# A change to a kernel

A Trainium2 kernel in raw Bass. Each change is traced through the code before it is run; then its result is given, and at the end why.

## The inputs

From the reference program:

~~~python
D_MODEL = 1024
BATCH = 1
SEQ = 512
DEPTH = 2
N_MIXERS = 2
EXPAND = 2
D_INNER = EXPAND * D_MODEL
HEAD_SIZE = 64
N_HEADS = D_INNER // HEAD_SIZE
LORA_DECAY = 64
LORA_A = 64
LORA_V = 32
N_LERP = 6
CONV_WIDTH = 3
N_RWKV = (DEPTH + 1) // 2
N_CONV = DEPTH // 2
RMS_EPS = 1e-6
GN_EPS = 64e-5
L2_EPS = 1e-12
DEPTH_2 = 1
CHUNK = 64
Q_BLOCK = 128
MIX = D_MODEL
W_LRU = MIX // 2
LRU_BLOCKS = 8
LRU_BW = W_LRU // LRU_BLOCKS
LRU_C = 8.0
CONV_A = 4
SB_HEADS = 4
SB_DH = MIX // 4 // SB_HEADS
SB_W = SB_HEADS * SB_DH
DF_HEADS = 4
DF_DV = MIX // 4 // DF_HEADS
DF_DQK = DF_DV // 2
DF_W = DF_HEADS * DF_DV
D_FF = ((8 * D_MODEL // 3 + 255) // 256) * 256
CONV_FF = 3
EPS = 1e-6
IN_SIZES = [W_LRU, W_LRU, SB_W, SB_W, SB_W, DF_W, DF_W, DF_W]
P_IN = sum(IN_SIZES)
_drawn_inputs = setup_inputs
def setup_inputs(seed=0):
    out = dict(first_inputs(seed))
    for name, value in second_inputs(seed + 1).items():
        if name != "x":
            out[name + "_2"] = value
    return out
def setup_inputs(seed=0):
    import zlib
    import numpy as np
    out = dict(_drawn_inputs(seed))
    spreads = {}
    factors = {'a_w1': 3.423,
     'a_w2': 3.43,
     'a_lnw': 3.863,
     'a_lnb': 3.524,
     'norm1_g_2': 3.2,
     'conv_a_b_2': 8.134,
     'b_rgate_2': 34.947,
     'b_igate_2': 32.836,
     'lam_k1_2': 8.0,
     'subln_g_2': 27.882,
     'norm2_g_2': 11.216,
     'conv_ff_b_2': 23.057,
     'final_g_2': 22.881}
    for name, (base, spread) in spreads.items():
        noise = np.random.default_rng([zlib.crc32(name.encode()), seed]).standard_normal(out[name].shape)
        drawn = base * np.exp(spread * noise) if base else spread * noise
        out[name] = __import__('jax').numpy.asarray(drawn.astype(out[name].dtype))
    for name, factor in factors.items():
        out[name] = (out[name] * factor).astype(out[name].dtype)
    return out
~~~

## The kernel

This version passes the check below. Parts that the changes do not touch are left out, as marked.

~~~python
from contextlib import ExitStack
import numpy as np
import concourse.bass as bass
from concourse import mybir
ALU = mybir.AluOpType
ACT = mybir.ActivationFunctionType
AX_X = mybir.AxisListType.X
F32 = mybir.dt.float32
F32R = mybir.dt.float32r
P = 128
T = 512
D = 1024
DC = D // P
DI = 2048
IC = DI // P
HD = 64
NCH = T // HD
TB = T // P
LORA = 64
RMS_EPS = 1e-6
GN_EPS = 64e-5
EXP_HALF = 0.6065306597126334
LRU = 512
DFF = 2816
FC = DFF // P
PIN = 2560
IN_ORDER = np.r_[0:1536, 1792:2304, 1536:1792, 2304:2560]
LVL = 6
FAR = 1e30
DIST = [0, 1 * P, 3 * P, 6 * P, 10 * P]
LN2 = 0.6931471805599453
RAW, RING = 2, 4
SPLIT_DONE, LOADED = 6, 8
LAM_INIT = 0.8 - 0.6 * float(np.exp(0.0))
PARAMS = [("a_norm", D), ("a_mu", 6 * D), ("a_w0", DI), ("a_a0", DI), ("a_kk", DI), ("a_ka", DI), ("a_rk", DI),
          ("a_lnw", DI), ("a_lnb", DI), ("b_norm", D), ("b_conv", 3 * DI), ("final_norm", D), ("norm1_g_2", D),
          ("conv_a_w_2", 4 * LRU), ("conv_a_b_2", LRU), ("b_rgate_2", LRU), ("b_igate_2", LRU), ("lru_lambda_2", LRU),
          ("subln_g_2", P),
          ("norm2_g_2", D), ("conv_ff_w_2", 6 * DFF), ("conv_ff_b_2", 2 * DFF), ("final_g_2", D)]
PCOL = {}
_at = 0
for _name, _len in PARAMS:
    PCOL[_name] = _at
    _at += _len // P
NPAR = _at
CONSTS = [("ident", P), ("head_sum", P), ("head_mean", P), ("row_mean", P), ("center", P), ("score_mask", 2 * HD),
          ("level_first", HD), ("level_mask", 5 * HD), ("scan_keep", T), ("eye", HD),
          ("minus_after", P), ("minus_all", P), ("before", P)]
CCOL = {}
# ... lines 50 to 54 left out
def constants():
# ... lines 56 to 63 left out
    put("row_mean", np.full((P, P), 1.0 / D))
# ... lines 65 to 104 left out
def products(pe, out, w_hi, w_lo, x_hi, x_lo, ks, first=True, last=True):
    for n, k in enumerate(ks):
        w = slice(n * P, (n + 1) * P)
        pe.matmul(out, w_hi[:, w], x_hi[:, k, :], start=(first and n == 0), stop=False)
        pe.matmul(out, w_hi[:, w], x_lo[:, k, :], start=False, stop=False)
        m = pe.matmul(out, w_lo[:, w], x_hi[:, k, :], start=False, stop=(last and n == len(ks) - 1))
    return m
def split_lo(dve, lo, full, hi):
    return dve.tensor_tensor(lo, full, hi.bitcast(F32), ALU.subtract)
# ... lines 114 to 117 left out
def program(nc, ins, out):
    with ExitStack() as top:
        def sbt(ctx, name, shape, dt=F32, side="left"):
            return ctx.enter_context(nc.sbuf_tensor(name, shape, dt, side=side))
        def pair(ctx, name, chunks, side="left"):
            return [sbt(ctx, name + part, [P, chunks, T], F32R, side) for part in ("_hi", "_lo")]
        psum = top.enter_context(nc.psum_tensor("bank", [P, 8, T], F32))
        bank = [psum[:, i, :] for i in range(8)]
        con = sbt(top, "con", [P, NCON])
        par = sbt(top, "par", [P, NPAR])
        eps = sbt(top, "eps", [P, 3])
        C = {n: con[:, CCOL[n]:CCOL[n] + k] for n, k in CONSTS}
        V = {n: par[:, PCOL[n]:PCOL[n] + k // P] for n, k in PARAMS}
        K = dict(nc=nc, ins=ins, out=out, bank=bank, psum=psum, C=C, V=V, eps=eps, con=con, par=par, sbt=sbt, pair=pair)
        with ExitStack() as right:
            gate = K["gate"] = sbt(right, "gate", [P, IC, T], side="right")
            K["gate_at"] = nc.sbuf_top
            K["mixpar"] = sbt(right, "mixpar", [P, IC, 8])
            K["dense"] = Sems(nc, right, "dense")
            K["ring_at"] = at = -(-nc.sbuf_base // 32) * 32
            K["ring"] = [nc.alloc_sbuf_tensor_at(n, [P, k, DC * P], d, offset=at + 4 * DC * P * f) for n, k, f, d in
                         (("raw", RAW, 0, F32), ("w_hi", RING, RAW, F32R), ("w_lo", RING, RAW + RING, F32R))]
            K["y"] = [nc.alloc_sbuf_tensor_at(n, [P, IC, T], F32R, offset=a) for n, a in
                      (("y_hi", at + 4 * DC * P * (RAW + 2 * RING)), ("y_lo", K["gate_at"]))]
            out1 = [ins["w_out1"][n, :, k * P:(k + DC) * P] for n in range(DC) for k in range(0, IC, DC)]
            K["out1"] = [out1[0], out1[2], out1[1], out1[3]] + out1[4:]
            with ExitStack() as left:
                K["lerp"] = {n: pair(left, f"lerp_{n}", DC) for n in "kv"}
                K["r_all"] = nc.dram_tensor("r_all", (IC, P, T), F32).ap()
                K["hidden"] = sbt(left, "hidden", [P, T])
                lerp_phase(K)
                rwkv_phase(K)
            dense_phase(K)
def lerp_phase(K):
    nc, ins, bank, C, V = (K[n] for n in ("nc", "ins", "bank", "C", "V"))
    eps, gate, lerp, hidden, mixpar = (K[n] for n in ("eps", "gate", "lerp", "hidden", "mixpar"))
    RING, JOBS = 2, 4
    N = 2 * IC
    with ExitStack() as ctx:
        S = Sems(nc, ctx, "lerp")
        x = K["sbt"](ctx, "x_in", [P, DC, T])
# ... lines 159 to 176 left out
        def _(sp):
            def load(n):
                need(sp, S("wlo"), n - RING + 1)
                sp.dma_start(raw[:, n % RING, :], ins["w_g" if n < IC else "w_r"][n % IC])\
                    .then_inc(S(f"w{n % RING}"), 16)
            for n in range(4):
                two = slice(2 * n, 2 * n + 2)
                sp.dma_start(x[:, two, :], ins["x"][:, two, :]).then_inc(S(f"x{n}"), 16)
            at = CCOL["row_mean"]
            sp.dma_start(K["con"][:, at:at + P], ins["consts"][:, at:at + P]).then_inc(S("row_mean"), 16)
            sp.dma_start(K["par"][:, :], ins["params"]).then_inc(S("param"), 16)
            for n in range(RING):
                load(n)
            sp.dma_start(wl[:, :, :], ins["lora1"][:, :, 0:LORA]).then_inc(S("wl"), 16)
            if at:
                sp.dma_start(K["con"][:, 0:at], ins["consts"][:, 0:at]).then_inc(S("const"), 16)
            sp.dma_start(K["con"][:, at + P:], ins["consts"][:, at + P:]).then_inc(S("const"), 16)
# ... lines 194 to 196 left out
            for n in range(RING, N):
                load(n)
                if n == JOBS:
                    sp.wait_ge(S("hid_mm"), 1)
                    sp.dma_start(wl[:, :, :], ins["lora1"][:, :, LORA:P]).then_inc(S("wl"), 16)
# ... lines 202 to 207 left out
            sp.wait_ge(S("const"), 16 * (1 + (at > 0)))
# ... lines 209 to 224 left out
        def _(act):
# ... lines 226 to 242 left out
            def kept(n, j):
                act.wait_ge(S("norm_out"), j + 1)
                if n == 0:
                    need(act, S("lerp_lo"), j - 1)
                    to = full[:, j % 2, :]
                else:
                    to = tmp[0][:, j, :]
                act.activation(to, h[:, j, :], ACT.Copy, scale=rest[:, n, j:j + 1]).then_inc(S("own" if n == 0 else "own_w"), 1)
# ... lines 251 to 294 left out
        def _(pe):
# ... lines 296 to 298 left out
            def job(n, ks=range(DC)):
                if ks[0] == 0:
                    pe.wait_ge(S("wlo"), n + 1)
# ... lines 302 to 306 left out
                at = n % RING
                m = products(pe, bank[2 + n % JOBS][:, :], w_hi[:, at, ks[0] * P:], w_lo[:, at, ks[0] * P:],
                             x_hi, x_lo, ks, ks[0] == 0, ks[-1] == DC - 1)
                if ks[-1] == DC - 1:
# ... lines 311 to 336 left out
        def _(dve):
# ... lines 338 to 355 left out
            def split(n):
                dve.wait_ge(S("whi"), n + 1)
                split_lo(dve, w_lo[:, n % RING, :], raw[:, n % RING, :], w_hi[:, n % RING, :]).then_inc(S("wlo"), 1)
            def whole(e):
# ... lines 360 to 367 left out
            def lo(e):
                name, j = SPLIT[e]
                dve.wait_ge(S("lerp_hi"), e + 1)
                split_lo(dve, pairs[name][1][:, j, :], full[:, e % 2, :], pairs[name][0][:, j, :])\
# ... lines 372 to 384 left out
            for j in range(DC):
                whole(j)
# ... lines 387 to 396 left out
            for n in range(N):
                if n == IC - 1:
                    for e in (3 * DC, 3 * DC + 1):
                        lo(e)
                        whole(e + 2)
# ... lines 402 to 412 left out
                if JOBS <= n < JOBS + DC:
                    e = DC + 2 * (n - JOBS)
                    whole(e)
                    whole(e + 1)
                    lo(e)
                    lo(e + 1)
                if n == IC - 2:
                    whole(3 * DC)
                    whole(3 * DC + 1)
                if n == IC - 1:
                    for e in range(3 * DC + 2, 4 * DC):
                        lo(e)
                        if e + 2 < 4 * DC:
                            whole(e + 2)
def rwkv_phase(K):
    nc, ins, bank, psum, C, V = (K[n] for n in ("nc", "ins", "bank", "psum", "C", "V"))
    eps, gate, lerp, hidden, mixpar, sbt = (K[n] for n in ("eps", "gate", "lerp", "hidden", "mixpar", "sbt"))
    out_raw, out_hi, out_lo = K["ring"]
    y, D = K["y"], K["dense"]
    with ExitStack() as ctx:
        S = Sems(nc, ctx, "mix")
# ... lines 434 to 437 left out
        rt, bonus = sbt(ctx, "rt", [P, 2, T]), sbt(ctx, "bonus", [P, 2, T])
# ... lines 439 to 448 left out
        inv, low, invT = (sbt(ctx, n, [P, 2, TB, HD]) for n in ("inv", "low", "invT"))
# ... lines 450 to 457 left out
        GK, GV = bank[0:2]
# ... lines 459 to 468 left out
        rows = (slice(0, HD), slice(HD, P))
        heads = lambda at: psum[:, 6:8, at:at + half].rearrange("p h (b t) -> p h b t", t=HD)
# ... lines 471 to 477 left out
        def cols(n):
            return slice(n * HD, (n + 1) * HD)
# ... lines 480 to 482 left out
        def _(sp):
            def load(c, p=None):
                need(sp, S("wlo_k"), c)
                sp.dma_start(raw["k"][:, :], ins["w_k"][c]).then_inc(S("w_k"), 16)
                need(sp, S("lora_mm"), 2 * c)
                sp.dma_start(lora[:, :], ins["lora2"][c]).then_inc(S("w_lora"), 16)
                need(sp, S("wlo_v"), 2 * c)
                sp.dma_start(raw["v"][:, :], ins["w_v"][c]).then_inc(S("w_v"), 16)
# ... lines 491 to 498 left out
            for g in range(LOADED):
                need(sp, D("wlo"), g - RAW + 1)
                sp.dma_start(out_raw[:, g % RAW, :], K["out1"][g]).then_inc(D(f"w{g % RAW}"), 16)
        @block.gpsimd
        def _(pool):
# ... lines 504 to 516 left out
                pool.tensor_scalar(tha[:, :], tha[:, :], 0.5, 0.5, ALU.mult, ALU.add).then_inc(S("a"), 1)
            def chunk_ends(n, p):
                pool.wait_ge(S("exp"), 2 * n + 1)
                need(pool, S("st"), 7 * (n - 1))
                apart(pool)
                pool.tensor_scalar(ends[:, p, :].rearrange("p (n t) -> p n t", t=1), decays[:, :, HD:HD + 1], 1.0, 0.0,
                                   ALU.mult, ALU.add).then_inc(S("ends"), 1)
            def step(c, p=None):
                q = c % 2 if p is None else p
                if not (isinstance(c, int) and c == IC - 1):
                    prepare(c + 1, 1 - q)
                    chunk_ends(c + 1, 1 - q)
            pool.memset(decays[:, :, 0:1], 1.0).then_inc(S("ones"), 1)
# ... lines 530 to 535 stand in the diff
                    .then_inc(D("y1_lo"), 1)
        @block.scalar
        def _(act):
            def tanh_decay(n, q):
                act.wait_ge(S("lora_mm"), 2 * n + 1)
                act.wait_ge(S("chan"), n + 1)
                need(act, S("cum"), n)
                act.activation(ld[:, :], GV[:, :], ACT.Tanh, bias=chan[:, q, 0:1], scale=0.5).then_inc(S("tanh_w"), 1)
            def tanh_rate(n, q):
                act.wait_ge(S("lora_mm"), 2 * n + 2)
                need(act, S("bet"), n)
                act.activation(tha[:, :], GK[:, :], ACT.Tanh, bias=chan[:, q, 1:2], scale=0.5)\
                    .then_inc(S("tanh_a"), 1)
# ... lines 549 to 556 left out
            def keys(n, q):
# ... lines 558 to 567 left out
            def values(n):
                act.wait_ge(S("v_mm"), n + 1)
                need(act, S("bonus"), n)
# ... lines 571 to 601 left out
            def swapped(c, lv):
                if lv == 0:
                    act.wait_ge(S("inv0"), 2 * c + 2)
# ... lines 605 to 613 left out
                y_banks = psum[:, 2:4, 0:half].rearrange("p j (b t) -> p b j t", t=HD)
                act.activation(parity(yc[:, :]), y_banks, ACT.Copy).then_inc(S("y"), 1)
                act.activation(parity(yv[:, :]), y_banks, ACT.Square).then_inc(S("ysq"), 1)
            def out_split(g):
                act.wait_ge(D(f"w{g % RAW}"), 16 * (g // RAW) + 16)
                need(act, D("used"), g - RING + 1)
                act.activation(out_hi[:, g % RING, :], out_raw[:, g % RAW, :], ACT.Copy).then_inc(D("whi"), 1)
            def y_whole(*ks):
                for k in ks:
                    act.wait_ge(S("gated"), k + 1)
                    act.activation(y[0][:, k, :], gate[:, k, :], ACT.Copy).then_inc(D("y1_hi"), 1)
            def step(c, p=None):
# ... lines 626 to 667 stand in the diff
                act.wait_ge(S("tkg_mm"), c + 1)
                for h in range(2):
                    act.activation(NTG[:, :, h, :], X[h][:, :].rearrange("p (b t) -> p b t", t=P), ACT.Copy)\
                        .then_inc(S("tkg"), 1)
                if not last:
                    exps(c + 1)
                if more(c):
                    split(c + 2, "k")
                elif not last:
                    out_split(0)
                else:
                    y_whole(14)
                    out_split(4)
                if not last:
# ... lines 682 to 684 left out
                elif not last:
                    act.wait_ge(S("v_mm"), IC)
                    y_whole(0, 1)
                    out_split(1)
                    y_whole(2, 3, 4)
            split(0, "k")
            split(0, "v")
            keys(0, 0)
            tanh_decay(0, 0)
            tanh_rate(0, 0)
            logs(None, 0)
            roots(None, 0)
            exps(0)
            split(1, "k")
            values(0)
            split(1, "v")
            run(step)(act)
            out_split(5)
            outputs(IC - 1)
            logs(IC - 1, None)
            roots(IC - 1, None)
            y_whole(IC - 1)
        @block.tensor
        def _(pe):
            def dense(n, name, out):
                hi, lo = wts[name]
                for j in range(DC):
                    w = slice(j * P, (j + 1) * P)
                    if j == 0:
                        if name == "k":
                            pe.wait_ge(S("wlo_k"), n + 1)
                            need(pe, S("bonus"), n)
                        else:
                            pe.wait_ge(S("wlo_v"), 2 * n + 2)
                            pe.wait_ge(S("tanh_w"), n + 1)
                            need(pe, S("mv"), 2 * n)
                    pe.matmul(out[:, :], hi[:, w], lerp[name][0][:, j, :], start=(j == 0), stop=False)
                    yield
                    pe.matmul(out[:, :], hi[:, w], lerp[name][1][:, j, :], start=False, stop=False)
                    yield
# ... lines 725 to 727 left out
                    yield
            def low_rank(n):
# ... lines 730 to 733 left out
                for j, to in enumerate((GV, GK)):
                    pe.matmul(to[:, :], lora[rows[j], :], hidden[rows[j], :], start=True, stop=True)\
# ... lines 736 to 756 left out
            def turn(c, k):
# ... lines 758 to 762 left out
                for b in range(TB):
                    tk = slice(b * P, (b + 1) * P)
# ... lines 765 to 778 left out
            def up_products(c, lv):
                pe.wait_ge(S("low"), LV * c + lv + 1)
                pe.wait_ge(S("swap"), 2 * ((LV + 1) * c + lv + 1))
                apart(pe)
                for b in range(TB):
                    for h in range(2):
                        for j in range(2):
                            right = invT[rows[j], 0, b, :] if h == 0 else swapT[rows[1 - j], b, :]
                            m = pe.matmul(X[h][rows[j], cols(TB + b)], low[rows[j ^ h], h, b, :], right,
# ... lines 788 to 802 left out
            def chain(c, i):
                b, j = divmod(i, 2)
                pe.wait_ge(S("st"), 7 * c + i)
                apart(pe)
                if i < NCH - 1:
                    for h in range(2):
                        m = pe.matmul(STATE[j][rows[h], cols(b)], phi[rows[h], i, :],
                                      st[rows[h], i, :], start=False, stop=True, skip_group_check=True)
                    m.then_inc(S("st_mm"), 1)
                if i == 1:
                    pe.wait_ge(S("rh"), c + 1)
                    apart(pe)
                for h in range(2):
                    m = pe.matmul(YS[j][rows[h], cols(b)], st[rows[h], i, :], rh[rows[h], cols(i)],
# ... lines 817 to 844 stand in the diff
            project = projection()
            def step(c, p=None):
                q = c % 2 if p is None else p
                last = isinstance(c, int) and c == IC - 1
                first = isinstance(c, int) and c == 0
                keys = iter(()) if last else dense(c + 1, "k", GK)
                values = iter(()) if last else dense(c + 1, "v", GV)
                def fill(some, k, late=0):
                    for _ in range(late if last else k):
                        next(project if last else some, None)
                def states(i):
                    if not first:
                        chain(c - 1, i)
                pe.wait_ge(S("bet"), c + 1)
                pe.wait_ge(S("kap"), c + 1)
                pe.wait_ge(S("rt"), c + 1)
                need(pe, S("tkg"), 2 * c)
                apart(pe)
                scores(bet, X, q).then_inc(S("la_mm"), 1)
                pe.wait_ge(S("kd"), c + 1)
                need(pe, S("phi"), 2 * c)
# ... lines 866 to 872 stand in the diff
                up_products(c, 0)
                states(2)
                turn(c, 0)
                fill(keys, 3, 3)
                low_products(c, 1)
                states(3)
                fill(keys, 3, 3)
                up_products(c, 1)
                states(4)
                turn(c, 1)
                fill(keys, 1, 3)
                low_products(c, 2)
                states(5)
                fill(keys, 3, 3)
# ... lines 887 to 889 left out
                if not last:
                    low_rank(c + 1)
                else:
                    fill(keys, 0, 3)
# ... lines 894 to 896 left out
                fill(keys, 0, 3)
                up_products(c, 3)
                if not last:
                    key_sums(c + 1)
                else:
                    fill(keys, 0, 3)
# ... lines 903 to 905 left out
                fill(keys, 0, 3)
# ... lines 907 to 915 left out
                fill(values, 2, 3)
                pe.wait_ge(S("mv"), 2 * c + 2)
# ... lines 918 to 927 left out
                fill(values, 12, 9)
# ... lines 929 to 949 left out
                if not last:
                    bonus_sums(c + 1)
                fill(values, 2, 3)
# ... lines 953 to 962 left out
                fill(values, 24)
# ... lines 964 to 979 left out
        def _(dve):
# ... lines 981 to 992 left out
            def split(n, name, part, parts):
                dve.wait_ge(S("whi_" + name), n + 1)
                at = slice(part * DC * P // parts, (part + 1) * DC * P // parts)
                split_lo(dve, wts[name][1][:, at], raw[name][:, at], wts[name][0][:, at])\
# ... lines 997 to 1037 left out
            def bonuses(n, p):
# ... lines 1039 to 1041 left out
                dve.tensor_tensor(bonus[:, p, :], GK[:, :], vT[:, :], ALU.mult).then_inc(S("bonus"), 1)
            def finished(c, p):
# ... lines 1044 to 1046 left out
                dve.wait_ge(S("aff"), c + 1)
                dve.wait_ge(S("bonus"), c + 1)
                dve.scalar_tensor_tensor(out=yv[:, :], in0=yc[:, :], scalar=affine[:, 0:1], in1=bonus[:, p, :],
                                         op0=ALU.mult, op1=ALU.add).then_inc(S("plus"), 1)
                dve.wait_ge(S("plus"), c + 1)
                dve.scalar_tensor_tensor(out=gate[:, c, :], in0=yv[:, :], scalar=affine[:, 1:2], in1=gate[:, c, :],
                                         op0=ALU.add, op1=ALU.mult).then_inc(S("gated"), 1)
            def masked(dst, src, sem):
                dve.tensor_tensor(dst.rearrange("p b k t -> p b (k t)"), pairs(src), over(C["score_mask"], TB),
                                  ALU.mult).then_inc(S(sem), 1)
            def state(c, q, i):
                dve.wait_ge(S("st_mm"), 7 * c + i)
                b, j = divmod(i - 1, 2)
# ... lines 1060 to 1071 stand in the diff
                first = isinstance(c, int) and c == 0
                def states(i):
                    if not first:
                        state(c - 1, 1 - q, i)
                def masked_low(lv):
                    dve.wait_ge(S("low_mm"), LV * c + lv + 1)
                    dve.tensor_tensor(low[:, :, :, :], heads(0), over2(C["level_mask"][:, lv * HD:(lv + 1) * HD]),
                                      ALU.mult).then_inc(S("low"), 1)
                def added(lv):
                    dve.wait_ge(S("up_mm"), LV * c + lv + 1)
                    up = dve.tensor_tensor(invT[:, :, :, :], invT[:, :, :, :], heads(half), ALU.add)
                    if lv < LV - 1:
                        up.then_inc(S("up"), 1)
# ... lines 1085 to 1088 left out
                if not last:
                    channels(c + 1, 1 - q)
                dve.wait_ge(S("la_mm"), c + 1)
                for h in range(2):
                    masked(LA[:, h], X[h][:, :], "la")
                dve.wait_ge(S("la"), 2 * c + 2)
                dve.tensor_tensor(both(invT[:, :, :, :]), LA[:, :, :, 0, :].rearrange("p h b k -> p (h b) k"),
                                  over(C["level_first"], 2 * TB), ALU.mult).then_inc(S("inv0"), 1)
                dve.wait_ge(S("inv0"), 2 * c + 1)
                dve.tensor_tensor(both(invT[:, :, :, :]), both(invT[:, :, :, :]), over(C["eye"], 2 * TB), ALU.add)\
                    .then_inc(S("inv0"), 1)
                dve.wait_ge(S("inv0"), 2 * c + 2)
                dve.transpose(both(inv[:, :, :, :]), both(invT[:, :, :, :])).then_inc(S("inv"), 1)
                dve.wait_ge(S("mk_mm"), c + 1)
                for h in range(2):
# ... lines 1104 to 1109 stand in the diff
                states(4)
# ... lines 1111 to 1117 stand in the diff
                states(6)
# ... lines 1119 to 1128 stand in the diff
                    clamp(c + 1)
                added(4)
                if not last:
                    decay(c + 1)
                    key_factor(c + 1)
                    bonus_products(c + 1, 1 - q)
                    normed(c + 1)
                    rated(c + 1)
                else:
                    out_split(3)
                if not first:
                    affines(c - 1)
                    finished(c - 1, 1 - q)
                dve.wait_ge(S("phi_mm"), c + 1)
                for j in range(2):
                    at = slice(2, 7, 2) if j == 0 else slice(1, 6, 2)
                    dve.tensor_tensor(phi[:, at, :], thin(ROT[j][:, half:T])[:, 1 - j:4 - j, :], over(C["eye"], 3),
# ... lines 1146 to 1150 left out
                if not last:
# ... lines 1152 to 1157 left out
                elif not last:
                    out_split(0)
                if not last:
# ... lines 1161 to 1167 left out
            key_factor(0)
            bonus_products(0, 0)
            normed(0)
            rated(0)
            reads(0, 0)
            removed_keys(0)
            removals(0)
            decayed_keys(0)
            split(1, "k", 0, 1)
            bonuses(0, 0)
            run(step)(dve)
            for i in range(2, NCH):
                state(IC - 1, 1, i)
            affines(IC - 1)
            out_split(4)
            out_split(5)
            finished(IC - 1, 1)
            dve.wait_ge(D("y1_hi"), IC)
            split_lo(dve, y[1][:, IC - 1, :], gate[:, IC - 1, :], y[0][:, IC - 1, :]).then_inc(D("y1_last"), 1)
def inv_count(c, lv):
    return LVL * c + lv + 1
def dense_phase(K):
    nc, ins, out, bank, psum, C, V, sbt, gate, eps = (K[n] for n in ("nc", "ins", "out", "bank", "psum", "C", "V",
                                                                     "sbt", "gate", "eps"))
    LRUCH = 4
    GELU = float(np.sqrt(2.0 / np.pi))
    SB_SCALE, DF_SCALE = 64 ** -0.5, 32 ** -0.5
    SLOPE = [2.0 ** (-8.0 * (n + 1) / 4) for n in range(4)]
    UNITS, AT = [], {}
    def stage(tag, parts):
        AT[tag] = len(UNITS)
        UNITS.extend(parts)
    cut = lambda w, kt: [w[n, :, k * P:min(k + DC, kt) * P] for n in range(DC) for k in range(0, kt, DC)]
    stage("out1", K["out1"])
    stage("conv", [ins["w_conv"][n, j] for n in range(IC) for j in range(4)])
    stage("out2", cut(ins["w_out2"], IC))
# ... lines 1204 to 1221 left out
    stage("in2", [ins["w_in2"][k] for k in HEAD])
    stage("items", [w for kind, n in ITEMS for w in ([ins["w_out3"][n, :, 0:4 * P]] if kind == "o" else
                                                     [ins["w_in2"][k] for k in columns[kind](n)])])
# ... lines 1225 to 1232 left out
    stage("out3", [ins["w_out3"][n, :, 4 * P:DC * P] for n in range(DC)])
    stage("up", [ins["w_up"][n, g] for n in range(FC) for g in range(2)])
    stage("down", cut(ins["w_down"], FC))
    LAST = len(UNITS)
    with ExitStack() as ctx:
        S = K["dense"]
        raw, w_hi, w_lo = K["ring"]
        def place(name, chunks):
            at = -(-nc.sbuf_base // 32) * 32
            return sbt(ctx, name, [P, chunks, T]), at
        def over(name, at, chunk, chunks, dt=F32R):
            return nc.alloc_sbuf_tensor_at(name, [P, chunks, T], dt, offset=at + 4 * T * chunk)
        _, ring_at = place("ring", 2 * (RAW + 2 * RING))
        room, room_at = place("room", 35)
        assert (ring_at, room_at) == (K["ring_at"], K["ring_at"] + 4 * DC * P * (RAW + 2 * RING))
# ... lines 1248 to 1266 left out
        ZAT = [0, 512, 1024, 896]
# ... lines 1268 to 1277 left out
        BANK = (5, 7)
# ... lines 1279 to 1282 left out
        parts = [(over(f"ff_{n}", a, 0, IC), over(f"ff_{n}_end", room_at, c, FC - IC))
                 for n, a, c in (("hi", room_at, IC), ("lo", gate_at, FC))]
        ff = [lambda k, p=p: p[0][:, k, :] if k < IC else p[1][:, k - IC, :] for p in parts]
        rows = (slice(0, HD), slice(HD, P))
        N = lambda i: T - i * P
        of = lambda pair_: lambda k: (pair_[0][:, k, :], pair_[1][:, k, :])
        OUT = {"out1": (0, of(y), IC, "y1_lo", "b_norm"), "out2": (4, of(y), IC, "y2_lo", "gain2"),
               "out3": (0, lambda k: m(k + 4), 4, "m_lo", "norm2_g_2"),
               "down": (0, lambda k: (ff[0](k), ff[1](k)), FC, "ff_lo", None)}
        SUMS = {"out1": [("plain", 2)], "out2": [("plain", 6), ("next", 7)], "out3": [("plain", 6)],
# ... lines 1293 to 1295 left out
        wide = lambda tag: 4 if tag == "out1" else 2
        @block.sync
        def _(sp):
            for j in range(0, DC, 2):
                sp.dma_start(x[:, j:j + 2, :], ins["x"][:, j:j + 2, :]).then_inc(S(f"x{j}"), 16)
            for g in range(LOADED, LAST):
                need(sp, S("wlo"), g - RAW + 1)
                width = UNITS[g].shape[-1]
                sp.dma_start(raw[:, g % RAW, 0:width], UNITS[g]).then_inc(S(f"w{g % RAW}"), 16)
                if g == AT["conv"]:
                    sp.dma_start(lam[:, :, :],
                                 ins["lam"].rearrange("(o a) b -> o a b", o=1).broadcast_to([P, 4, 32]))\
                        .then_inc(S("lam"), 16)
                    sp.wait_ge(S("wbd0"), 1)
                    for r in range(2):
                        for q in range(2):
                            sp.dma_start(wbd[rows[r], q, :, rows[r]], ins["w_lru"][rows[r], q]).then_inc(S("wbd"), 16)
                    sp.dma_start(dist, ins["distance"][:, DIST[3]:DIST[4]]).then_inc(S("dist"), 16)
# ... lines 1314 to 1329 left out
        def _(pe):
            def ready_order(g):
                return AT["out3"] <= g < AT["up"]
            def unit(g, to, src, ks, start, stop, ready=None):
                pe.wait_ge(S("wlo"), g + 1)
                for i, k in enumerate(ks):
# ... lines 1336 to 1339 left out
                    whi, wlo = (w[:, g % RING, tile * P:(tile + 1) * P] for w in (w_hi, w_lo))
                    begin, end = start and i == 0, stop and i == len(ks) - 1
                    pe.matmul(to, whi, hi, start=begin, stop=False)
                    pe.matmul(to, whi, lo, start=False, stop=False)
                    last = pe.matmul(to, wlo, hi, start=False, stop=end)
                last.then_inc(S("used"), 1)
            def out_stage(tag):
                at, src, kt, ready, _ = OUT[tag]
                for n in range(2 if tag == "out1" else 0, DC):
                    need(pe, S(tag + "_added"), n + 1 - wide(tag))
                    for u_ in range(per(tag)):
                        unit(AT[tag] + per(tag) * n + u_, bank[at + n % wide(tag)][:, :], src,
                             range(u_ * DC, min(u_ * DC + DC, kt)), u_ == 0, u_ == per(tag) - 1,
                             ready if n == 0 else None)
            def totals(tag):
                for name, at in SUMS[tag]:
                    pe.wait_ge(S(f"{tag}_sum_{name}"), DC - 1)
                    pe.matmul(bank[at][:, :], C["row_mean"], sq[name][:, 0, :], start=True, stop=True)\
                        .then_inc(S(f"{tag}_total_{name}"), 1)
            def conv_stage():
                for n in range(IC):
                    for j in range(4):
# ... lines 1362 to 1366 left out
                        if n == 0 and j == 0:
                            totals("out1")
# ... lines 1369 to 1380 left out
            def between():
                for i, (kind, n) in enumerate(ITEMS):
                    for q in range(2 if kind == "g" else 1):
                        t = turn_of(i) + q
                        to = bank[BANK[t % 2]]
# ... lines 1386 to 1389 left out
                        if kind == "g":
# ... lines 1391 to 1393 left out
                            pe.matmul(to[:, :], wbd[:, q, n, :], xc, start=True, stop=True).then_inc(S("rg_mm"), 1)
                            yield
                            continue
                        g = unit_of(i)
                        pe.wait_ge(S("wlo"), g + 1)
                        if kind in "vw":
                            pe.wait_ge(S("wlo"), g + 2)
                            for b in range(2):
                                at = 2 * (kind == "w") + b
                                tk, part = slice(at * P, (at + 1) * P), to[:, 2 * b * P:2 * (b + 1) * P]
                                for k in range(DC):
                                    whi, wlo = (w[:, g % RING:g % RING + 2, k * P:(k + 1) * P] for w in (w_hi, w_lo))
                                    pe.matmul(part, h[0][:, k, tk], whi, start=(k == 0), stop=False)
                                    pe.matmul(part, h[0][:, k, tk], wlo, start=False, stop=False)
                                    last = pe.matmul(part, h[1][:, k, tk], whi, start=False, stop=(k == DC - 1))
                                    if b == 1 and k == DC - 1:
                                        if kind == "v":
                                            last.then_inc(S("v_mm"), 1)
                                        else:
                                            last.then_inc(S("used"), 2)
                                    if k % 2:
                                        yield
                            continue
                        ks, src = (range(4), m) if kind == "o" else (range(DC), of(h))
                        for k in ks:
# ... lines 1419 to 1421 left out
                            whi, wlo = (w[:, g % RING, k * P:(k + 1) * P] for w in (w_hi, w_lo))
                            pe.matmul(to[:, :], whi, hi, start=(k == 0), stop=False)
                            pe.matmul(to[:, :], whi, lo, start=False, stop=False)
                            last = pe.matmul(to[:, :], wlo, hi, start=False, stop=(k == len(ks) - 1))
                            if k == len(ks) - 1:
                                last.then_inc(S("used"), 1)
                            yield
            def attention():
                steps = between()
                def fill(n, s_):
                    for _ in range(STEPS[n][s_]):
                        next(steps)
# ... lines 1434 to 1442 left out
                for n in range(4):
                    hp, op = rows[n % 2], rows[1 - n % 2]
                    fill(n, 0)
                    if n == 2:
                        pe.wait_ge(S("copied"), evacuated(ITEMS.index(("q", 15))))
                    for b in range(TB):
# ... lines 1449 to 1452 left out
                        for m_ in range(2):
                            r = slice(hp.start + 32 * m_, hp.start + 32 * m_ + 32)
# ... lines 1455 to 1457 left out
                        fill(n, 1 + b)
                    pe.wait_ge(S("spm"), 2 * n + 2)
                    for i in range(TB - 1, -1, -1):
                        at = ZAT[i]
                        t = pe.matmul(zs[:, at:at + N(i)], C["minus_after"], sp_[:, at:at + N(i)], start=True,
                                      stop=(i == TB - 1), skip_group_check=True)
                        for j in range(i + 1, TB):
                            t = pe.matmul(zs[:, at + (j - i) * P:at + N(i)], C["minus_all"],
# ... lines 1466 to 1468 left out
                    fill(n, 5)
# ... lines 1470 to 1478 left out
                    fill(n, 6)
# ... lines 1480 to 1489 left out
                    fill(n, 7)
# ... lines 1491 to 1498 left out
                    fill(n, 8)
# ... lines 1500 to 1502 left out
                    fill(n, 9)
# ... lines 1504 to 1511 left out
            out_stage("out1")
# ... lines 1513 to 1521 left out
        def _(act):
            def split(g):
                if g >= LAST or g < SPLIT_DONE:
                    return
                width = UNITS[g].shape[-1]
                act.wait_ge(S(f"w{g % RAW}"), 16 * (g // RAW) + 16)
                need(act, S("used"), g - RING + 1)
                act.activation(w_hi[:, g % RING, 0:width], raw[:, g % RAW, 0:width], ACT.Copy).then_inc(S("whi"), 1)
# ... lines 1530 to 1546 left out
            def factor(tag, name, to):
                (at,) = [b for s, b in SUMS[tag] if s == name]
                act.wait_ge(S(f"{tag}_total_{name}"), 1)
                act.activation(rs[:, to, :], bank[at][:, :], ACT.Ln, bias=eps[:, 0:1]).then_inc(S(tag + "_ln"), 1)
                act.wait_ge(S(tag + "_ln"), 1)
            def conv_stage():
                for n in range(IC):
                    g = AT["conv"] + 4 * n + RING
                    split(g)
                    if n == 0:
                        factor("out1", "plain", 0)
# ... lines 1558 to 1623 left out
            def whole(k):
# ... lines 1625 to 1627 left out
            def behind(n, s_):
# ... lines 1629 to 1636 left out
                if (n, s_) == (3, 2):
                    for k in range(4):
                        whole(k)
                if (n, s_) == (3, 5):
                    act.wait_ge(S("sb_out"), 2)
                    act.wait_ge(S("dout"), 1)
                    whole(4)
                    whole(5)
            def attention():
# ... lines 1646 to 1692 left out
                whole(6)
                act.wait_ge(S("dout"), 2)
                whole(7)
            def up_stage():
                for n in range(FC):
                    g = AT["up"] + 2 * n + RING
                    for q in range(2):
# ... lines 1700 to 1703 left out
                        at = FC * q + n
                        act.wait_ge(S("z"), 2 * n + q + 1)
                        need(act, S("ff"), n)
                        act.activation(uu[:, q, :], z[:, q, :], ACT.Identity, bias=V["conv_ff_b_2"][:, at:at + 1],
                                       scale=V["conv_ff_w_2"][:, 4 * FC + at:4 * FC + at + 1]).then_inc(S("u0"), 1)
# ... lines 1709 to 1713 left out
            out_stage("out1", 1)
# ... lines 1715 to 1724 left out
        def _(dve):
            def split(g):
                if g >= LAST or g < SPLIT_DONE:
# ... lines 1728 to 1730 left out
                split_lo(dve, w_lo[:, g % RING, 0:width], raw[:, g % RAW, 0:width], w_hi[:, g % RING, 0:width])\
                    .then_inc(S("wlo"), 1)
            def out_stage(tag, step, extra_work=None):
                at, _, _, _, gain = OUT[tag]
                U = per(tag)
                for n in range(DC):
# ... lines 1737 to 1739 left out
                    dve.wait_ge(S("used"), g + U)
                    if tag == "out1" and n % 2 == 0:
# ... lines 1742 to 1744 left out
                    dve.tensor_tensor(x[:, n, :], x[:, n, :], bank[at + n % wide(tag)][:, :], ALU.add)\
# ... lines 1746 to 1759 left out
            def conv_stage():
                tap = lambda j, n: V["b_conv"][:, j * IC + n:j * IC + n + 1]
                for n in range(IC):
# ... lines 1763 to 1767 left out
                    dve.wait_ge(S("used"), g + 1)
# ... lines 1769 to 1772 left out
                    dve.wait_ge(S("used"), g + 2)
# ... lines 1774 to 1789 left out
                    dve.wait_ge(S("used"), g + 3)
# ... lines 1791 to 1805 left out
                    dve.wait_ge(S("used"), g + 4)
# ... lines 1807 to 1811 left out
            def keep(n):
                dve.wait_ge(S("y2_hi"), n + 1)
                split_lo(dve, y[1][:, n, :], full, y[0][:, n, :]).then_inc(S("y2_lo"), 1)
# ... lines 1815 to 1892 left out
            def in_stage():
                for k in range(4):
# ... lines 1895 to 1907 left out
                    dve.wait_ge(S("used"), g + 1)
# ... lines 1909 to 1911 left out
            def part(k):
                dve.wait_ge(S("m_hi"), k + 1)
                split_lo(dve, m(k)[1], mixed[:, ORDER[k], :], m(k)[0]).then_inc(S("m_lo"), 1)
            def behind(n, s_):
                for i in ended(n, s_):
# ... lines 1917 to 1920 left out
                    elif kind != "g":
                        dve.wait_ge(S("used"), unit_of(i) + 1 + (kind == "w"))
# ... lines 1923 to 2010 left out
            def diagonal(t, done):
                mask = C["before"].rearrange("p (o t) -> p o t", o=1).broadcast_to([P, 2, P])
                for at, step in ((0, 512), (896, 128)):
                    two = t[:, at:at + 2 * step].rearrange("p (j t) -> p j t", j=2)[:, :, 0:P]
                    dve.tensor_tensor(two, two, mask, ALU.mult).then_inc(S(done), 1)
            def up_stage():
                for n in range(FC):
                    g = AT["up"] + 2 * n
                    for q in range(2):
                        at = FC * q + n
                        tap = lambda k: V["conv_ff_w_2"][:, 2 * FC * k + at:2 * FC * k + at + 1]
# ... lines 2022 to 2024 left out
                        dve.wait_ge(S("used"), g + q + 1)
# ... lines 2026 to 2047 left out
                    split_lo(dve, ff[1](n), ufull, ff[0](n)).then_inc(S("ff_lo"), 1)
            dve.tensor_tensor(gain2[:, :], V["final_norm"], V["norm1_g_2"], ALU.mult).then_inc(S("gain2"), 1)
            out_stage("out1", 1)
# ... lines 2051 to 2064 left out
def layout(inputs):
# ... lines 2066 to 2077 left out
    o["w_out1"] = tiles(a["a_w_out"][0])
    cbug = tiles(a["b_w_in"][0]).reshape(4, IC, P, D)
# ... lines 2080 to 2086 left out
    up = tiles(a["w_ff_up_2"][0]).reshape(2, FC, P, D)
# ... lines 2088 to 2090 left out
def kernel(**inputs):
    import concourse.bacc as bacc
    from concourse.bass_utils import run_bass_kernel_spmd
    nc = bacc.Bacc("TRN2", target_bir_lowering=False, num_devices=1)
    arrays = layout(inputs)
    ins = {n: nc.dram_tensor(f"in_{n}", a.shape, F32, kind="ExternalInput").ap() for n, a in arrays.items()}
    out = nc.dram_tensor("out_y", (P, DC, T), F32, kind="ExternalOutput").ap()
    program(nc, ins, out)
    r = run_bass_kernel_spmd(nc, [{f"in_{n}": a for n, a in arrays.items()}], core_ids=[0])
    y = r.results[0]["out_y"]
    return np.ascontiguousarray(y.transpose(2, 1, 0).reshape(1, T, D))
~~~

## The check

Each version is built for the chip and then run in the instruction-level simulator with its race detector on. The run must end, and the outputs must be finite and agree with the reference within bounds. A version can fail by a data race, a semaphore race, a deadlock, NaN or inf, wrong values, a read of memory that it has not written, or a refusal by the build. The simulator fills memory that was never written with NaN and refuses most reads of bytes that still belong to an earlier tile.

## Change 1, to the kernel above

~~~diff
--- before.py
+++ after.py
@@ -530,6 +530,7 @@
             prepare(0, 0)
             chunk_ends(0, 0)
             run(step)(pool)
+            pool.wait_ge(S("inv0"), 2 * IC)
             for k in range(IC - 1):
                 pool.wait_ge(D("y1_hi"), k + 1)
                 pool.tensor_tensor(y[1][:, k, :], gate[:, k, :], y[0][:, k, :].bitcast(F32), ALU.subtract)\
@@ -626,42 +627,34 @@
                 last = isinstance(c, int) and c == IC - 1
                 first = isinstance(c, int) and c == 0
                 q = c % 2 if p is None else p
+                if last:
+                    y_whole(5, 6, 7)
                 swapped(c, 0)
+                if last:
+                    y_whole(8, 9, 10, 11, 12, 13)
                 turned(c, 0)
-                if last:
-                    y_whole(5)
                 swapped(c, 1)
-                if last:
-                    y_whole(6)
                 swapped(c, 2)
                 turned(c, 1)
                 if not last:
                     keys(c + 1, 1 - q)
                 else:
                     out_split(2)
-                    y_whole(7)
                 swapped(c, 3)
                 turned(c, 2)
                 if not last:
                     tanh_decay(c + 1, 1 - q)
                     tanh_rate(c + 1, 1 - q)
-                else:
-                    y_whole(8)
                 turned(c, 3)
                 if last:
                     out_split(3)
-                    y_whole(9)
                 if not first:
                     outputs(c - 1)
-                if last:
-                    y_whole(10)
                 swapped(c, 4)
                 act.preload_act_table_set("natural_log")
                 act.wait_ge(S("mv_mm"), c + 1)
                 for h, from_ in enumerate((ROT[1], GV)):
                     act.activation(XK[:, :, h, HD:P], thin(from_[:, 0:half]), ACT.Copy).then_inc(S("mv"), 1)
-                if last:
-                    y_whole(11, 12, 13)
                 swapped(c, LV)
                 logs(None if first else c - 1, None if last else c + 1)
                 roots(None if first else c - 1, None if last else c + 1)
@@ -817,28 +810,34 @@
                                   start=False, stop=True, skip_group_check=True)
                 if i == NCH - 1:
                     m.then_inc(S("y_mm"), 1)
-            def projected(n, k, done=False):
+            def projected(n, k, whole=True, low=True):
                 g, w = n + 2 * (k // DC), slice(k % DC * P, (k % DC + 1) * P)
-                pe.wait_ge(D("wlo"), g + 1)
-                pe.wait_ge(*((D("y1_lo"), k + 1) if k < IC - 1 else (D("y1_last"), 1)))
-                if k == 0:
-                    if n == 0:
-                        pe.wait_ge(S("bonus"), IC)
-                    else:
-                        pe.wait_ge(S("mv"), 2 * IC)
                 to = (GK, GV)[n][:, :]
-                pe.matmul(to, out_hi[:, g, w], y[0][:, k, :], start=(k == 0), stop=False)
-                yield
-                pe.matmul(to, out_hi[:, g, w], y[1][:, k, :], start=False, stop=False)
-                yield
-                m = pe.matmul(to, out_lo[:, g, w], y[0][:, k, :], start=False, stop=(k == IC - 1))
-                if k % DC == DC - 1:
-                    m.then_inc(D("used"), 1)
-                yield
+                if whole:
+                    pe.wait_ge(D("wlo"), g + 1)
+                    pe.wait_ge(D("y1_hi"), k + 1)
+                    if k == 0:
+                        if n == 0:
+                            pe.wait_ge(S("bonus"), IC)
+                        else:
+                            pe.wait_ge(S("mv"), 2 * IC)
+                    pe.matmul(to, out_hi[:, g, w], y[0][:, k, :], start=(k == 0), stop=False)
+                    yield
+                    pe.matmul(to, out_lo[:, g, w], y[0][:, k, :], start=False, stop=False)
+                    yield
+                if low:
+                    pe.wait_ge(*((D("y1_lo"), k + 1) if k < IC - 1 else (D("y1_last"), 1)))
+                    m = pe.matmul(to, out_hi[:, g, w], y[1][:, k, :], start=False, stop=(k == IC - 1))
+                    if k % DC == DC - 1:
+                        m.then_inc(D("used"), 1)
+                    yield
             def projection():
-                for n in range(2):
-                    for k in range(IC - 2):
-                        yield from projected(n, k)
+                for k in range(IC - 2):
+                    yield from projected(0, k, low=False)
+                for k in range(IC - 2):
+                    yield from projected(0, k, whole=False)
+                for k in range(IC - 2):
+                    yield from projected(1, k)
                 for k in (IC - 2, IC - 1):
                     for n in range(2):
                         yield from projected(n, k)
@@ -866,7 +865,7 @@
                 need(pe, S("rh"), c)
                 apart(pe)
                 scores(kd, ROT, q).then_inc(S("mk_mm"), 1)
-                fill(keys, 11, 3)
+                fill(keys, 11, 10)
                 low_products(c, 0)
                 states(1)
                 fill(keys, 3, 3)
@@ -1060,12 +1059,14 @@
                 dve.tensor_scalar(st[:, i, :], STATE[j][:, cols(b)], ends[:, q, i - 1:i], None, ALU.mult)\
                     .then_inc(S("st"), 1)
             both = lambda t: t.rearrange("p h b k -> p (h b) k")
-            def out_split(g):
+            def out_split(g, parts=(0, 1)):
                 dve.wait_ge(D("whi"), g + 1)
                 if g == 2:
                     dve.wait_ge(S("v_mm"), IC)
-                split_lo(dve, out_lo[:, g % RING, :], out_raw[:, g % RAW, :], out_hi[:, g % RING, :])\
-                    .then_inc(D("wlo"), 1)
+                at = slice(parts[0] * DC * P // 2, (parts[-1] + 1) * DC * P // 2)
+                low = split_lo(dve, out_lo[:, g % RING, at], out_raw[:, g % RAW, at], out_hi[:, g % RING, at])
+                if 1 in parts:
+                    low.then_inc(D("wlo"), 1)
             def step(c, p=None):
                 q = c % 2 if p is None else p
                 last = isinstance(c, int) and c == IC - 1
@@ -1104,6 +1105,8 @@
                     masked(MK[:, h], ROT[h][:, :], "mk")
                 masked_low(0)
                 states(2)
+                if last:
+                    out_split(1, (0,))
                 added(0)
                 states(3)
                 masked_low(1)
@@ -1111,7 +1114,7 @@
                 if not last:
                     split(c + 1, "v", 0, 2)
                 else:
-                    out_split(1)
+                    out_split(1, (1,))
                 added(1)
                 states(5)
                 masked_low(2)
@@ -1119,10 +1122,12 @@
                 if not last:
                     split(c + 1, "v", 1, 2)
                 else:
-                    out_split(2)
+                    out_split(2, (0,))
                 added(2)
                 states(7)
                 masked_low(3)
+                if last:
+                    out_split(2, (1,))
                 added(3)
                 masked_low(4)
                 if not last:
~~~

### Trace

1. Hunks in order.
 - Pool: one wait on `S("inv0")` >= 2*IC before the loop that writes `y[1]` chunks 0..14 and raises `D("y1_lo")`.
 - ACT `step`, last trip: `y_whole(5..13)` moves to just before and just after `swapped(c, 0)`; this touches `y[0]` and `D("y1_hi")`.
 - PE `projected`/`projection`: a high pass and a low pass for n = 0, then n = 1 whole; banks GK and GV, waits on `D("wlo")`, `D("y1_hi")`, `D("y1_lo")`, and the `D("used")` increments.
 - PE `step`: the first late fill goes from 3 to 10 pulls.
 - DVE `out_split`: takes halves; `D("wlo")` rises only with half 1.
 - DVE `step`, last trip: units 1 and 2 are split in halves at new places.

2. Pool wait. DVE raises `inv0` twice per trip, with the `level_first` product and the `eye` addition, so the total is 32 = 2*IC, reached in trip 15. Does that trip need Pool's `y1_lo` before then? DVE waits for `la`, which follows `la_mm` from PE's `scores(bet, X, q)`. That sits ahead of every fill of trip 15, so no `y1_lo` wait precedes it. The wait can be met.

3. Moved `y_whole`. Chunk k waits `S("gated")` >= k + 1. `finished(c - 1)` in trip 14 handles chunk 13, so `gated` reaches 14 without trip 15, and chunks 5..13 are available early. What do the writes overlay? `y_hi` starts 40 KiB after `ring_at`. The lerp pairs take 64 KiB from the left base, and `hidden` takes the next 2 KiB. Chunks 0..11 therefore lie on the v pair, chunk 12 on `hidden`, and chunk 13 on the first rwkv tensors, whose lines are left out. In trip 14 ACT already did `act.wait_ge(S("v_mm"), IC)`, which covers the v pair. `hidden` was last read by `low_rank(15)`, and `tanh_rate(15)` in trip 14 waited `lora_mm` >= 32. For chunk 13 the owner is not printed; nothing is concluded from it.

4. `projected` as arithmetic. With n = 0 and k = 0 the first matmul starts the group. The high pass gives hi*hi and lo*hi, and the low pass gives hi*lo, for k 0..13. Chunks 14 and 15 run with both flags set, and `stop=(k == IC - 1)` falls on the final one. The three products per chunk are all still issued. `used` rises in the order g = 0 (low pass, k = 7), 1 (n = 1, k = 7), 2, 3, which agrees with `need(act, D("used"), g - RING + 1)` for g = 4 and 5 being about slots 0 and 1. No sum is lost.

5. Halved `out_split`. For parts (0,), `at` is 0:512; for (1,), it is 512:1024; for the default, 0:1024. `wlo` rises once per unit, with the second half, and both halves are on DVE, whose queue the Trainium skill (PSUM) gives as strict FIFO. The `wlo` total stays one per unit. Order of the values: unit 0 in trip 14 makes 1; unit 1, half (1,), after `states(4)` of trip 15, makes 2; unit 2, half (1,), after `masked_low(3)`, makes 3.

6. Pull count in trip 15, where `fill` uses `late` and draws from `project`. The printed sequence is:
 - after `scores(kd, ROT, q)`: 10 pulls, total 10;
 - after `low_products(c, 0)`, `states(1)`: 3, total 13;
 - after `up_products(c, 0)`, `states(2)`, `turn(c, 0)`: 3, total 16;
 - after `low_products(c, 1)`, `states(3)`: 3, total 19;
 - then `up_products(c, 1)`.
 `project` is not touched in earlier trips, since `next(project if last else some, None)` takes it only when `last`.

7. Which chunk does each pull issue? In the first pass, `low=False` gives two yields per chunk. Pulls 1..10 are k = 0..4, needing `y1_hi` >= 5 (done by trip 14's `y_whole(2, 3, 4)`) and `wlo` >= 1 (unit 0, trip 14). Pulls 11..13 are k = 5 and half of k = 6; pulls 14..16 finish k = 6 and k = 7. They need `y1_hi` up to 8, which ACT provides at the head of its trip 15 with `y_whole(5, 6, 7)`. `bonus` >= 16 comes from `bonuses(15)`, due in trip 14. These sixteen can all proceed.

8. Pull 17 resumes into k = 8. There `g = 0 + 2 * (8 // 8) = 2`, so the line `pe.wait_ge(D("wlo"), g + 1)` asks for `wlo` >= 3. This stands on PE in the fourth fill, ahead of `up_products(c, 1)`. Is 3 reachable by then? By step 5, 3 needs DVE to run `out_split(2, (1,))`. The DVE order in trip 15 is `out_split(1, (0,))`, `added(0)`, `states(3)`, `masked_low(1)`, `states(4)`, `out_split(1, (1,))`, `added(1)`, `states(5)`, `masked_low(2)`, then `out_split(2, (0,))`, `added(2)`, `states(7)`, `masked_low(3)`, `out_split(2, (1,))`.

9. `added(1)` begins with `dve.wait_ge(S("up_mm"), LV * c + lv + 1)` at lv = 1. It adds the level 1 product from `heads(half)`, which `up_products(c, 1)` writes. The incrementing line is among those left out, but the count LV*c + 2 corresponds to the second `up_products` of the trip. PE cannot reach it, being held at pull 17. DVE cannot get past `added(1)`, so `wlo` stays at 2.

10. Can another engine supply the third increment? `D("wlo")` is raised before the dense phase only by DVE's `out_split`, once per unit; Pool raises `y1_lo` only. ACT does not help: its `out_split(2)`, which makes `whi` = 3, comes after `turned(c, 1)`, and PE's `turn(c, 1)` follows `up_products(c, 1)`. So unit 2's high half is also behind the same PE point.

11. Does the earlier order explain why this place was safe before? With three yields per chunk and 3 pulls per fill, k = 8 began at pull 25. The old totals were 3, 6, 9, 12, 15, 18, 21, 24, 27, so that pull fell in the ninth fill, after `up_products(c, 3)`. DVE's `out_split(2)` then came before `added(2)`, so it needed only `up_products(c, 1)`. The new counts pull it into the fourth fill, five fills earlier, while DVE's completion of unit 2 moved later. The disagreement with the constants is real.

12. Remaining place, the ACT wait for unit 4: `out_split(4)` needs `used` >= 1, which the low pass gives at pull 28 + 8 = 36. The printed fills reach 37 before the `mv` wait, so that would not itself stop. It is never reached.

13. Weighing. Arithmetic, the `used` order, the half splits and the Pool wait close; the unseen owner of chunk 13's bytes is no finding. The fault is a cycle: PE at `pe.wait_ge(D("wlo"), 3)` before `up_products(c, 1)`, DVE at `added(1)` waiting for that product, and `wlo` = 3 only behind `added(1)`. It depends on no timing, since every engine involved follows its own program order. The forecast is a hang in the last trip, c = 15.

Verdict before the run: it deadlocks (chance of passing: 3 in 100).

### Result

The version deadlocked.

~~~text
DeadlockException: Deadlock detected!
simulate(): machine quiescent with 20 timeline(s) still parked — deadlock:
  core 0 I-11423: parked on SemWait { wait: SyncWait { sync_type: semaphore, id: 147, ant_name: Some("dense_wlo"), wait_mode: sem_ge_imm, wait_value: Some(3), wait_reg: None }, receive_overhead_ns: 12 }
  core 0 I-13699: parked on SemWait { wait: SyncWait { sync_type: semaphore, id: 206, ant_name: Some("mix_up_mm"), wait_mode: sem_ge_imm, wait_value: Some(77), wait_reg: None }, receive_overhead_ns: 7 }
  core 0 I-1798: parked on SemWait { wait: SyncWait { sync_type: semaphore, id: 147, ant_name: Some("dense_wlo"), wait_mode: sem_ge_imm, wait_value: Some(3), wait_reg: None }, receive_overhead_ns: 0 }
  core 0 I-2074: parked on SemWait { wait: SyncWait { sync_type: semaphore, id: 161, ant_name: Some("dense_y1_hi"), wait_mode: sem_ge_imm, wait_value: Some(15), wait_reg: None }, receive_overhead_ns: 35 }
  core 0 I-3352: parked on SemWait { wait: SyncWait { sync_type: semaphore, id: 184, ant_name: Some("mix_up"), wait_mode: sem_ge_imm, wait_value: Some(62), wait_reg: None }, receive_overhead_ns: 8 }
[cut]
~~~

## Trying a fix

Steps 8 and 9 found this: I-11423 is PE at `dense_wlo` 3, I-13699 DVE at `mix_up_mm` 77 = 5·15 + 2. Pull 17 must wait until `up_products(c, 3)`; moving the pulls keeps the early high pass and the halved splits.

~~~diff
--- before.py
+++ after.py
@@ -876,12 +876,12 @@
                 low_products(c, 1)
                 states(3)
-                fill(keys, 3, 3)
+                fill(keys, 3)
                 up_products(c, 1)
                 states(4)
                 turn(c, 1)
-                fill(keys, 1, 3)
+                fill(keys, 1)
                 low_products(c, 2)
                 states(5)
-                fill(keys, 3, 3)
+                fill(keys, 3)
                 up_products(c, 2)
                 states(6)
@@ -889,15 +889,12 @@
                 if not last:
                     low_rank(c + 1)
-                else:
-                    fill(keys, 0, 3)
                 low_products(c, 3)
                 states(7)
                 turn(c, 3)
-                fill(keys, 0, 3)
                 up_products(c, 3)
                 if not last:
                     key_sums(c + 1)
                 else:
-                    fill(keys, 0, 3)
+                    fill(keys, 0, 18)
                 low_products(c, 4)
                 mixed_values(c)
~~~

Sixteen pulls stop after chunk 7's high products. Pull 17 follows `up_products(c, 3)`, whose `low` wait proves that `masked_low(3)` ran; DVE's next work, `out_split(2, (1,))`, then needs only `whi` 3, which ACT can give. The moved fill ends at 34 and the `mv` wait still comes after 40 pulls, below pull 43. Two risks remain: the left-out tail of PE, and a race behind the deadlock, for instance over chunk 13's bytes. Both look modest. Chance of passing: 84 in 100.

The patched version passed the check.

The run confirms that the cycle is gone and that no race shows behind it; the patched version was not run on a chip. The try's "must wait until `up_products(c, 3)`" is too strong: pull 17 needs `wlo` 3, for which that call is a sufficient point. Its "needs only `whi` 3" leaves out the `v_mm` wait that `out_split` makes for unit 2; `out_split(2, (0,))`, earlier in DVE's queue, has already passed both waits. The patch cures the fault and adds no wait. It gives up the last trip's fills four to eight, whose 15 pulls move to the ninth.

## Why change 1 failed

An engine's queue must not wait for an increment that sits behind work the same queue issues later: here PE's wait for unit 2's split stood ahead of the product which DVE needs before that split. The late counts, with three yields per chunk, protected these lines before change 1, by keeping chunk 8 behind `up_products(c, 3)`. The Trainium skill's page on debugging hangs names unsatisfiable semaphore waits as a cause, so a chip would hang too (not run).

The trace in hindsight. Steps 8 and 9 decided it. Step 8's list of DVE's order leaves out `states(6)`, which stands between `masked_low(2)` and `out_split(2, (0,))`; the cycle is the same with it.

Step 11 is false in "it needed only `up_products(c, 1)`": the old `out_split(2)` also stood behind `masked_low(2)`, which waits `low_mm` for level 2, and behind ACT's third `whi`.

Step 12 is false in "The printed fills reach 37 before the `mv` wait": ten fills of 3 follow the first 10, making 40. The patched version keeps that total.

In the first run Pool's wait for `y1_hi` 15 shows that ACT had finished the moved `y_whole` calls, and it settles step 2: Pool had passed its `inv0` wait. PE also passed the `bonus` wait, which settles `bonuses(15)` "due in trip 14" in step 7 as far as the hang goes. Chunk 13's owner in step 3 rests on left-out lines; the patched version passed with that early write in place, so the check found no conflict there.

To carry over. When a change alters how many instructions a filler generator yields per chunk or how many are pulled, recount at which pull each unit's wait first falls, and check that its increment does not sit behind work the same queue issues later.
